# A change to a kernel

A Trainium2 kernel in raw Bass. Each change is traced through the code before it is run; then its result is given, and at the end why.

## The inputs

From the reference program:

~~~python
D_MODEL = 1024
BATCH = 1
SEQ = 256
DEPTH = 1
N_MEM = 256
MEM_HEADS = 4
MEM_HEAD_DIM = 128
MEM_WIDTH = MEM_HEADS * MEM_HEAD_DIM
GDN_HEADS = 4
GDN_HEAD_DIM = 128
GDN_WIDTH = GDN_HEADS * GDN_HEAD_DIM
GDN_CONV = 4
GDN_CHUNK = 64
CONV_WIDTH = 512
SHORT_CONV = 3
N_BRANCH = 3
N_EXPERTS = 32
TOP_K = 4
D_FF_EXPERT = 1024
SWIGLU_LIMIT = 7.0
SWIGLU_ALPHA = 1.702
MOE_BLOCK = 256
LN_EPS = 1e-5
RMS_EPS = 1e-6
DEEPNORM_ALPHA = (2 * DEPTH) ** 0.25
DEEPNORM_BETA = (8 * DEPTH) ** -0.25
IN_SPLIT_SIZES = (3 * GDN_WIDTH, GDN_HEADS, GDN_HEADS, GDN_WIDTH,
                  CONV_WIDTH, CONV_WIDTH, CONV_WIDTH, MEM_WIDTH, N_BRANCH * D_MODEL)
D_IN_PROJ = 3 * GDN_WIDTH + 2 * GDN_HEADS + GDN_WIDTH + 3 * CONV_WIDTH + MEM_WIDTH + N_BRANCH * D_MODEL
kernel_name = 'hybrid_gdn_shortconv_memxattn_moe_deepnorm'
_drawn_inputs = setup_inputs
def setup_inputs(seed: int = 0) -> dict:
    key = jax.random.key(seed)
    ks = jax.random.split(key, 24)
    f32 = jnp.float32
    L = DEPTH
    def nrm(k, shape, scale):
        return jax.random.normal(k, shape, f32) * scale
    dt = jnp.exp(jax.random.uniform(ks[7], (L, GDN_HEADS), f32, float(np.log(1e-3)), float(np.log(1e-1))))
    return {
        'x': nrm(ks[0], (BATCH, SEQ, D_MODEL), 1.0),
        'mem': nrm(ks[1], (BATCH, N_MEM, D_MODEL), 1.0),
        'ln0_g': 1.0 + nrm(ks[2], (D_MODEL,), 0.02),
        'ln0_b': nrm(ks[3], (D_MODEL,), 0.02),
        'w_in': nrm(ks[4], (L, D_MODEL, D_IN_PROJ), D_MODEL ** -0.5),
        'conv_qkv': nrm(ks[5], (L, GDN_CONV, 3 * GDN_WIDTH), GDN_CONV ** -0.5),
        'conv_mix': nrm(ks[6], (L, SHORT_CONV, CONV_WIDTH), SHORT_CONV ** -0.5),
        'a_log': jnp.log(jax.random.uniform(ks[8], (L, GDN_HEADS), f32, 1.0, 16.0)),
        'dt_bias': dt + jnp.log(-jnp.expm1(-dt)),
        'gdn_norm': 1.0 + nrm(ks[9], (L, GDN_HEAD_DIM), 0.02),
        'w_mem_kv': nrm(ks[10], (L, D_MODEL, 2 * MEM_WIDTH), D_MODEL ** -0.5),
        'w_br': nrm(ks[11], (L, N_BRANCH, GDN_WIDTH, D_MODEL), GDN_WIDTH ** -0.5),
        'w_o': nrm(ks[12], (L, D_MODEL, D_MODEL), DEEPNORM_BETA * D_MODEL ** -0.5),
        'ln1_g': 1.0 + nrm(ks[13], (L, D_MODEL), 0.02),
        'ln1_b': nrm(ks[14], (L, D_MODEL), 0.02),
        'w_router': nrm(ks[15], (L, D_MODEL, N_EXPERTS), D_MODEL ** -0.5),
        'b_router': nrm(ks[16], (L, N_EXPERTS), 0.01),
        'w_gate_up': nrm(ks[17], (L, N_EXPERTS, D_MODEL, 2 * D_FF_EXPERT), D_MODEL ** -0.5),
        'b_gate_up': nrm(ks[18], (L, N_EXPERTS, 2 * D_FF_EXPERT), 0.01),
        'w_down': nrm(ks[19], (L, N_EXPERTS, D_FF_EXPERT, D_MODEL), DEEPNORM_BETA * D_FF_EXPERT ** -0.5),
        'b_down': nrm(ks[20], (L, N_EXPERTS, D_MODEL), 0.01),
        'ln2_g': 1.0 + nrm(ks[21], (L, D_MODEL), 0.02),
        'ln2_b': nrm(ks[22], (L, D_MODEL), 0.02),
    }
def setup_inputs(seed=0):
    import zlib
    import numpy as np
    out = dict(_drawn_inputs(seed))
    spreads = {}
    factors = {'gdn_norm': 4.293,
     'b_router': 2.933,
     'b_gate_up': 8.0,
     'b_down': 8.0,
     'ln2_g': 2.751,
     'ln2_b': 2.828}
    for name, (base, spread) in spreads.items():
        noise = np.random.default_rng([zlib.crc32(name.encode()), seed]).standard_normal(out[name].shape)
        drawn = base * np.exp(spread * noise) if base else spread * noise
        out[name] = __import__('jax').numpy.asarray(drawn.astype(out[name].dtype))
    for name, factor in factors.items():
        out[name] = (out[name] * factor).astype(out[name].dtype)
    return out
~~~

## The kernel

This version passes the check below. Parts that the changes do not touch are left out, as marked.

~~~python
from contextlib import ExitStack
import concourse.bass as bass
from concourse import mybir
F32 = mybir.dt.float32
F32R = mybir.dt.float32r
I32 = mybir.dt.int32
U32 = mybir.dt.uint32
BF16 = mybir.dt.bfloat16
ALU = mybir.AluOpType
ACT = mybir.ActivationFunctionType
AX = mybir.AxisListType
P = 128
D = 1024
T = 256
NT = T // P
KD = D // P
H = 4
DH = 128
W = H * DH
NMEM = 256
CHUNK = 64
NPB = NT * H
LEVELS = 6
NE = 32
TOPK = 4
FF = 1024
CAP = 64
EXTRA = T * TOPK // CAP
ITEMS = NE + EXTRA + 1
SLOT = 4096
RAW = 3
PIECE = SLOT // 4
SPLITS = 3
EC = 6
RING = 10
ROUND = 5
ROUNDS = (NE - 2) // ROUND
assert ROUND * EC % RING == 0 and ROUNDS * ROUND == NE - 2
LN_EPS = 1e-5
RMS_EPS = 1e-6
ALPHA = 2 ** 0.25
LIMIT = 7.0
SWIGLU_ALPHA = 1.702
NOT_HERE = 1000.0
BIG = 1e30
C_QKV, C_AB = 0, 3 * W
C_Z = C_AB + 2 * H
C_XC, C_GB, C_GC, C_QM = C_Z + W, C_Z + 2 * W, C_Z + 3 * W, C_Z + 4 * W
C_GL = C_Z + 5 * W
MIXER_SLOTS = (
# ... lines 51 to 56 left out
N_MIX = len(MIXER_SLOTS)
GDN_STEPS = (
# ... lines 59 to 120 left out
SCHEDULE, PIECES_OF = mixer_schedule()
NOT_UNITS = ("g", "prep", "ln", "ya", "sum hi", "sum", "soft", "log decay")
UNITS = [s for s in SCHEDULE if s[0] not in NOT_UNITS]
BANKS = 3
def hybrid_layer(nc, x, mem, ln0_g, ln0_b, w_in, conv_qkv, conv_mix, a_log, dt_bias, gdn_norm,
                 w_mem_kv, w_br, w_o, ln1_g, ln1_b, w_router, b_router, w_gate_up, b_gate_up,
                 w_down, b_down, ln2_g, ln2_b, out):
    with ExitStack() as ctx:
        def sb(name, shape, dt=F32, scope=ctx):
            return scope.enter_context(nc.sbuf_tensor(name, shape, dt))
        def sem(name):
            return ctx.enter_context(nc.semaphore(name))
        ROW_MIX = 4 * 3 * H
        ROW_NORM = ROW_MIX + 3 * H
        ROW_G = ROW_NORM + 1
        ROW_B, N_ROWS = ROW_G + KD, ROW_G + 2 * KD
        ps = [ctx.enter_context(nc.psum_tensor(f"bank{n}", [P, 512], F32)) for n in range(8)]
        class Space:
            def __init__(self, tensor, size):
                self.tensor, self.size, self.used = tensor, size, 0
            def at(self, start, *shape):
                n = 1
                for k in shape:
                    n *= k
                assert start + n <= self.size, (start + n, self.size)
                a = self.tensor[:, start:start + n]
                if len(shape) == 2:
                    a = a.rearrange("p (a b) -> p a b", b=shape[1])
                return a
            def new(self, *shape):
                a, n = self.at(self.used, *shape), 1
                for k in shape:
                    n *= k
                self.used += n
                return a
# ... lines 156 to 165 left out
        before = sb("before", [P, P])
# ... lines 167 to 188 left out
        EARLY = 22000
        e = Space(sb("early", [P, EARLY], scope=early), EARLY)
        R = 1024
# ... lines 192 to 197 left out
        qT, kT, vT = qkvT[:, 0:H, :], qkvT[:, H:2 * H, :], qkvT[:, 2 * H:3 * H, :]
        kbe, vbeta = e.at(o_qkv + R, NPB, P), e.at(o_qkv + 2 * R, NPB, P)
        o_eb = e.used; expg = e.new(NPB, P)
        state, vnew = e.at(o_eb, H, DH), e.at(o_eb + W, H, DH)
        LT = e.new(NPB, P)
        kend = e.new(NPB, P)
# ... lines 204 to 206 left out
        decayT_o = e.used; decayT = e.new(NPB, P)
        yaT = e.at(decayT_o, H, T)
        o_gb = e.used; gb, xc = e.new(H, T), e.new(H, T)
        first_gates = e.at(o_gb, KD, T)
        upad_o = e.used; upad = e.new(H, T + 2)
        pT = e.at(upad_o, H, T)
        DEAD = e.used
        o_x = e.used; X, XT = e.new(NPB, P), e.new(NPB, P)
        lnp0 = e.at(o_x, 2, D)
        merged = e.at(o_x, KD, T)
        o_mem = e.used; mem_tok = e.new(NT, D)
        probs = e.at(o_mem, H, 2 * T).rearrange("p h (t m) -> p h t m", t=NT)
        gates = e.at(o_mem, KD, T)
        GATED = e.used
        act_hi, act_lo = (sb(n, [P, KD, T], F32R, early) for n in ("act_hi", "act_lo"))
        src_hi, src_lo = (sb(n, [P, KD, T], F32R, early) for n in ("src_hi", "src_lo"))
        w_ab, ab_rows = e.at(o_qkv + R, KD, 2 * H), e.at(o_qkv, T)
        w_hi, w_lo = (sb(n, [P, SPLITS, PIECE], F32R, early) for n in ("w_hi", "w_lo"))
        early.close()
        LATE = 36670
        l = Space(sb("late", [P, LATE]), LATE)
        first_slots = [l.new(SLOT) for _ in range(3)]
        bgu, bdown = l.new(2 * FF), l.new(D)
        lnp1 = l.new(2, D)
        assert l.used <= DEAD
        x_slotT = l.new(KD, CAP)
        up1, gate1 = l.new(512), l.new(512)
        h_tok = gate1
        slot_iota, part_iota, e_iota = l.new(P), l.new(P), l.new(NE)
        e_row, e_row_down = l.new(CAP), l.new(CAP)
        onehot, onehot_w = l.new(NT, CAP), l.new(NT, P)
        ranks, weights, ids = l.new(NT, ITEMS), l.new(NT, ITEMS), l.new(ITEMS)
        logits, el, mask = l.new(NT, NE), l.new(NT, NE), l.new(NT, NE)
        top_v, top_f, top_e = l.new(NT, 8), l.new(NT, 8), l.new(NT, 8)
        r_neg, r_sum, r_rec = l.new(NT), l.new(NT), l.new(NT)
        q16, sel, selb = l.new(EXTRA), l.new(EXTRA), l.new(EXTRA)
        cnt, ext, ext2 = l.new(1), l.new(1), l.new(1)
        assert l.used <= GATED, (l.used, GATED)
        hidT = lnp1[:, 0, 0:512].rearrange("p (a b) -> p a b", b=P)
        y_tok = lnp1[:, 0, 512:1024]
        scatter = lnp1[:, 1, 0:T]
        weightT = lnp1[:, 1, T:2 * T]
        sig1 = lnp1[:, 1, 512:1024]
        rankT = sig1[:, 0:T]
        late_slots = [l.new(SLOT) for _ in range(4)]
        x1T = l.at(l.used - KD * T, KD, T)
        RING_SLOTS = [raw[:, n, :] for n in range(RAW)] + first_slots + late_slots
        assert len(RING_SLOTS) == RING
# ... lines 255 to 260 left out
        lnp_in = [sem(f"lnp{n}_in") for n in range(3)]
        router_in, ebias_in = sem("router_in"), sem("ebias_in")
        piece_in = [sem(f"piece_in{n}") for n in range(4)]
        raw_in = [sem(f"raw_in{n}") for n in range(RAW)]
# ... lines 265 to 275 left out
        pool_chain, dve_chain, act_chain = sem("pool_chain"), sem("dve_chain"), sem("act_chain")
# ... lines 277 to 280 left out
        g_dve_scal, g_dve_sq = sem("g_dve_scal"), sem("g_dve_sq")
        att_max, att_p = sem("att_max"), sem("att_p")
        gate_used = sem("gate_used")
        yb_ready, yb_hi, yb_split = sem("yb_ready"), sem("yb_hi"), sem("yb_split")
        ya_ready, ya_hi, ya_split = sem("ya_ready"), sem("ya_hi"), sem("ya_split")
        sum_ready, sum_hi, sum_split = sem("sum_ready"), sem("sum_hi"), sem("sum_split")
        r_max, r_exp, r_mask, r_sel, r_cols, r_items = (sem(n) for n in (
            "r_max", "r_exp", "r_mask", "r_sel", "r_cols", "r_items"))
        moe_consts = sem("moe_consts")
        onehots, gathered, tokens_in = sem("onehots"), sem("gathered"), sem("tokens_in")
        chunks_used = sem("chunks_used")
        gu_done, gate_cut, sig_done, hid_done = sem("gu_done"), sem("gate_cut"), sem("sig_done"), sem("hid_done")
        up_cut, up_gate = sem("up_cut"), sem("up_gate")
        hid_turned, hid_copied = sem("hid_turned"), sem("hid_copied")
        down_done, y_copied = sem("down_done"), sem("y_copied")
        sc_turned, sc_copied, half_done = sem("sc_turned"), sem("sc_copied"), sem("half_done")
        half_out, out_stored = sem("half_out"), sem("out_stored")
        unit_at = {u: n for n, u in enumerate(UNITS)}
        def bank_of(u):
            return unit_at[u] % BANKS
        def turn_of(u):
            return unit_at[u] // BANKS + 1
        piece_end, joint = {}, 0
        for u in UNITS:
            for q in PIECES_OF.get(u, []):
                if len(PIECES_OF[u]) == 4 and q < PIECES_OF[u][3]:
                    joint += 1
                    piece_end[q] = (joint_piece, joint)
# ... lines 309 to 311 left out
        LO_ENGINE = ["dve" if q < 2 else "pool" if q % 2 == 0 or MIXER_SLOTS[q // 4][0] == "br" else "dve" for q in range(4 * N_MIX)]
        def lo_engine(q):
            return LO_ENGINE[q]
        def lo_count(q, who=None):
            return LO_ENGINE[:q + 1].count(who or LO_ENGINE[q])
        def piece_views(q):
            n, j = q // 4, q % 4
            kind = MIXER_SLOTS[n][0]
            flat, hi, lo = raw[:, n % RAW, :], w_hi[:, q % SPLITS, :], w_lo[:, q % SPLITS, :]
            if kind == "br":
                k, src = H, flat.rearrange("p (k n) -> p k n", k=H)[:, :, 2 * P * j:2 * P * (j + 1)]
            elif MIXER_SLOTS[n] == ("kv", W) or kind == "wo":
                k, src = 2, flat.rearrange("p (k n) -> p k n", k=KD)[:, 2 * j:2 * j + 2, :]
            else:
                k, src = KD, flat.rearrange("p (k n) -> p k n", k=KD)[:, :, P * j:P * (j + 1)]
            return src, hi.rearrange("p (k n) -> p k n", k=k), lo.rearrange("p (k n) -> p k n", k=k)
        def as_f32(a):
            return a.bitcast(F32)
        GP, GD, GA = {}, {}, {}
# ... lines 331 to 339 left out
        def act_gdn(act, name):
# ... lines 341 to 369 left out
            elif name.startswith("state"):
                c = int(name[5:])
                rows = slice(CHUNK * (c % 2), CHUNK * (c % 2) + CHUNK)
                act.wait_ge(g_pe, GP[name])
                a.copy(o_tok[rows, c // 2, :], ps[7][rows, :]).then_inc(g_act, 1)
            elif name == "olen":
                act.wait_ge(g_dve, GD["state3"] + 1)
                a.activation(o_rs, o_ss, ACT.Sqrt, bias=eps_rms[:, 0:1], scale=1.0 / DH).then_inc(g_act, 1)
        def nkcT_of(t):
            return nkcT[:, :, t * P:(t + 1) * P]
        def pt4(h):
            return pT[:, 2 * (h % 2):2 * (h % 2) + 2, :]
        def pe_gdn(pe, name):
            mm, tr = nc.tensor.matmul, nc.tensor.transpose
            def out4(n):
                return ps[4 + n // 4][:, (n % 4) * P:(n % 4 + 1) * P]
            def spread(a, t, n):
                return a[:, t, n:n + 1].broadcast_to([P, P])
            def chunk_T(a, p):
                return a[:, p % H, (p // H) * P:(p // H + 1) * P]
# ... lines 390 to 482 left out
        def dve_gdn(v, name, step):
            d = nc.vector
            def flat(a):
                return a.rearrange("p a b -> p (a b)")
# ... lines 487 to 533 left out
                def scaled(out, n, t, by):
                    by = by[:, t, :].rearrange("p (h a) -> p h a", a=1).broadcast_to([P, H, P])
                    return d.tensor_tensor(out[:, t * H:(t + 1) * H, :], ps[n][:, :].rearrange("p (h n) -> p h n", h=H), by, ALU.mult)
# ... lines 537 to 561 left out
            elif name.startswith("vnew"):
                c = int(name[4:])
                rows = slice(CHUNK * (c % 2), CHUNK * (c % 2) + CHUNK)
                v.wait_ge(g_pe, GP[name])
                d.tensor_copy(flat(vnew)[rows, :], ps[6][rows, :]).then_inc(g_dve, 1)
            elif name.startswith("state"):
                c = int(name[5:])
# ... lines 569 to 580 left out
            elif name == "olen":
                v.wait_ge(g_act, GA["state3"])
                of = o_tok.rearrange("p t (h n) -> p (t h) n", h=H)
                step(d.tensor_tensor(LT, of, of, ALU.mult))
                d.tensor_reduce(o_ss, LT, AX.X, ALU.add).then_inc(g_dve, 1)
                v.wait_ge(g_act, GA[name])
                step(d.reciprocal(o_rs, o_rs))
# ... lines 588 to 596 left out
        def wait_copied(eng, kind, count):
            units = [u for u in UNITS if u[0] == kind][:count]
            for b in range(BANKS):
                turns = [turn_of(u) for u in units if bank_of(u) == b]
                if turns:
                    eng.wait_ge(bank_free[b], max(turns))
        def prep_lo(eng, ops, q, who):
            if lo_engine(q) == who:
                src, hi, lo = piece_views(q)
                eng.wait_ge(split_hi, q + 1)
                ops.tensor_tensor(lo, src, as_f32(hi), ALU.subtract).then_inc(split_lo[who], 1)
# ... lines 608 to 623 left out
        def raw_spent(sp, n):
            for who in split_lo:
                sp.wait_ge(split_lo[who], lo_count(4 * n + 3, who))
        def chunk_dma(sp, c, gu, dn, dst, landed):
            if c < 4:
                src = gu[2 * P * c:2 * P * (c + 1), :].rearrange("(p k) n -> p (k n)", k=2)
            else:
                src = dn[4 * P * (c - 4):4 * P * (c - 3), :].rearrange("(p k) n -> p (k n)", k=4)
            sp.dma_start(dst, src).then_inc(landed, 16)
        RING_IN = raw_in + first_in + late_in
        MIXER_FILLS = [len(range(r or RAW, N_MIX, RAW)) if r < RAW else 0 for r in range(RING)]
        def ring_place(m, rounds=0):
            r = m % RING
            fill = m // RING + 1 + MIXER_FILLS[r]
            return RING_SLOTS[r], RING_IN[r], (rounds * (ROUND * EC // RING) + fill) * 16
        def item_places(i, rounds=0):
            return [ring_place(EC * i + c, rounds) for c in range(EC)]
        def further_places(i):
            return [(slot, landed, 16 * i + (count - 16 * (NE - 1))) for slot, landed, count in item_places(NE - 1)]
        def chunk_spent(eng, m, items=0):
            i, c = items + m // EC, m % EC
            if c == 3:
                eng.wait_ge(gu_done, i + 1)
            elif c == 5:
                eng.wait_ge(down_done, i + 1)
            else:
                eng.wait_ge(chunks_used, 4 * i + (c + 1 if c < 3 else 4))
        EARLY_CHUNKS = {15: 3, 16: 4, 17: 5}
        block = ctx.enter_context(nc.Block())
        @block.sync
        def _(sp):
            def bcast(dst, src, done):
                sp.dma_start(dst, src).then_inc(done, 16)
# ... lines 657 to 660 left out
            bcast(lnp0[:, 1, :], ln0_b.rearrange("(a d) -> a d", a=1).broadcast_to([P, D]), lnp_in[0])
            rows = small_rows
            sp.dma_start(rows[0:ROW_MIX, :], conv_qkv[0].rearrange("j (c p) -> (j c) p", p=P)).then_inc(rows_in, 16)
            sp.dma_start(rows[ROW_MIX:ROW_NORM, :], conv_mix[0].rearrange("j (c p) -> (j c) p", p=P)).then_inc(rows_in, 16)
            sp.dma_start(rows[ROW_NORM:ROW_G, :], gdn_norm).then_inc(rows_in, 16)
            sp.dma_start(rows[ROW_G:ROW_B, :], ln1_g[0].rearrange("(c p) -> c p", p=P)).then_inc(rows_in, 16)
            sp.dma_start(rows[ROW_B:N_ROWS, :], ln1_b[0].rearrange("(c p) -> c p", p=P)).then_inc(rows_in, 16)
            sp.dma_start(w_ab, w_in[0].rearrange("(k p) n -> p k n", p=P)[:, :, C_AB:C_AB + 2 * H]).then_inc(ab_in, 16)
            sp.dma_start(adt[:, 0, :], a_log.broadcast_to([P, H])).then_inc(adt_in, 16)
            sp.dma_start(adt[:, 1, :], dt_bias.broadcast_to([P, H])).then_inc(adt_in, 16)
            sp.dma_start(wr[:], w_router[0].rearrange("(k p) e -> p k e", p=P)).then_inc(router_in, 16)
            sp.dma_start(br_bc[:], b_router.broadcast_to([P, NE])).then_inc(router_in, 16)
            for n in range(1, N_MIX):
                slot_dma(sp, n)
                if n in EARLY_CHUNKS:
                    sp.wait_ge(ya_ready, 1)
                    c = EARLY_CHUNKS[n]
                    chunk_dma(sp, c, w_gate_up[0, 0], w_down[0, 0], *ring_place(c)[0:2])
            sp.wait_ge(ya_split, 1)
            sp.wait_ge(yb_split, 1)
            sp.dma_start(bgu[0:NE, :], b_gate_up[0]).then_inc(ebias_in, 16)
            sp.dma_start(bdown[0:NE, :], b_down[0]).then_inc(ebias_in, 16)
            bcast(lnp1[:, 0, :], ln1_g.broadcast_to([P, D]), lnp_in[1])
            bcast(lnp1[:, 1, :], ln1_b.broadcast_to([P, D]), lnp_in[1])
            for c in range(RAW):
                raw_spent(sp, N_MIX - RAW + (c - N_MIX) % RAW)
                chunk_dma(sp, c, w_gate_up[0, 0], w_down[0, 0], *ring_place(c)[0:2])
            sp.wait_ge(bank_full[bank_of(("wo", 1, 1))], turn_of(("wo", 1, 1)))
            for c in range(EC):
                if EC + c == RING - 1:
                    sp.wait_ge(bank_full[bank_of(("logits", 1))], turn_of(("logits", 1)))
                if EC + c >= RING:
                    chunk_spent(sp, EC + c - RING)
                chunk_dma(sp, c, w_gate_up[0, 1], w_down[0, 1], *ring_place(EC + c)[0:2])
            with sp.Fori(0, ROUNDS) as j:
                for u in range(ROUND):
                    ex = ROUND * j + (2 + u)
                    gu = w_gate_up[0, bass.ds(ex, 1), :, :].rearrange("e d f -> (e d) f")
                    dn = w_down[0, bass.ds(ex, 1), :, :].rearrange("e d f -> (e d) f")
                    for c in range(EC):
                        m = EC * (2 + u) + c
# ... lines 702 to 723 left out
        def _(pool):
            chain = [0]
            def step(ins):
                chain[0] += 1
                ins.then_inc(pool_chain, 1)
                pool.wait_ge(pool_chain, chain[0])
            eng = nc.gpsimd
            step(eng.memset(ones[:], 1.0))
            eng.affine_select(out=ident[:], in_=ones[:], pattern=[[-1, P]], compare_op=ALU.is_equal,
                              fill=0.0, base=0, channel_multiplier=1).then_inc(consts, 1)
            eng.memset(eps_ln, LN_EPS)
            eng.memset(eps_rms, RMS_EPS).then_inc(consts, 1)
            eng.memset(qkv_pad[:, :, 0:3], 0.0)
            eng.memset(upad[:, :, 0:2], 0.0).then_inc(pads, 1)
            def masks():
# ... lines 739 to 749 left out
                step(eng.tensor_copy(block_ones[:], blocks[:, LEVELS, :]))
                step(eng.affine_select(out=block_upper[:], in_=block_ones[:], pattern=[[1, P]],
                                       compare_op=ALU.is_ge, fill=0.0, base=0, channel_multiplier=-1))
                step(eng.tensor_scalar(negmask[:], block_upper[:], -1.0, BIG, ALU.add, ALU.mult))
                for n in range(LEVELS):
                    step(eng.tensor_tensor(level_mask[:, n, :], blocks[:, n + 1, :], blocks[:, n, :], ALU.subtract))
                for n in range(LEVELS):
                    ins = eng.affine_select(out=level_mask[:, n, :], in_=level_mask[:, n, :], pattern=[[1, P]],
                                            compare_op=ALU.is_gt, fill=0.0, base=0, channel_multiplier=-1)
                ins.then_inc(consts, 1)
            masks()
            MASK_LEVEL = {("g", "tokens"): 0}
# ... lines 762 to 766 left out
                    n = MASK_LEVEL[s]
                    if n == 0:
                        pool.wait_ge(g_dve, GD["scores"])
                    if n >= 2:
                        pool.wait_ge(g_pe, GP[f"lx{n - 2}"])
                    if n == 2:
                        pool.wait_ge(g_dve, GD["lx0"])
                    m = level_mask[:, n:n + 1, :].broadcast_to([P, NPB, P])
                    eng.tensor_tensor(LTs[n % 2], LT, m, ALU.mult).then_inc(g_pool, 1)
            pool.wait_ge(sum_split, KD)
            eng.iota(slot_iota.rearrange("p (a b) -> p a b", b=CAP), pattern=[[0, 2], [1, CAP]], base=0,
                     channel_multiplier=0, allow_small_or_imprecise_dtypes=True)
            eng.iota(part_iota, pattern=[[0, P]], base=0, channel_multiplier=1,
                     allow_small_or_imprecise_dtypes=True)
            eng.iota(e_iota, pattern=[[1, NE]], base=0, channel_multiplier=0,
                     allow_small_or_imprecise_dtypes=True)
            eng.memset(ranks, NOT_HERE)
            eng.memset(weights, 0.0)
            eng.memset(ids, 0.0).then_inc(moe_consts, 1)
            pool.wait_ge(lnp_in[1], 32)
            for t in range(NT):
                pool.wait_ge(bank_full[bank_of(("x1T", t, 1))], turn_of(("x1T", t, 1)))
                step(eng.tensor_tensor(hx[:, t, :], hx[:, t, :], lnp1[:, 0, :], ALU.mult))
                eng.tensor_tensor(hx[:, t, :], hx[:, t, :], lnp1[:, 1, :], ALU.add).then_inc(x1_ready, 1)
        @block.scalar
        def _(act):
            chain = [0]
            a = nc.scalar
            def step(ins):
                chain[0] += 1
                ins.then_inc(act_chain, 1)
                act.wait_ge(act_chain, chain[0])
            def ln_root_of(n, t):
                act.wait_ge(ln_var, NT * n + t + 1)
                a.activation(ln_std[:, t:t + 1], ln_mv[:, t, 1:2], ACT.Sqrt, bias=eps_ln[:, 0:1]).then_inc(ln_root, 1)
            def bank(u, n=T):
                return ps[bank_of(u)][:, 0:n]
            def silu(n):
                act.wait_ge(conv_done, n + 1)
                a.activation(qkvT[:, n, :], qkvT[:, n, :], ACT.Silu).then_inc(silu_done, 1)
# ... lines 807 to 909 left out
            def item(i):
                act.wait_ge(gate_cut, i + 1)
                a.activation(sig1, gate1, ACT.Sigmoid, scale=SWIGLU_ALPHA).then_inc(sig_done, 1)
                act.wait_ge(hid_turned, i + 1)
                a.copy(hidT.rearrange("p a b -> p (a b)"), ps[3][:, :]).then_inc(hid_copied, 1)
                act.wait_ge(down_done, i + 1)
                a.copy(y_tok[0:64, :], ps[3][0:64, :]).then_inc(y_copied, 1)
# ... lines 917 to 924 left out
        def _(pe):
            mm = nc.tensor.matmul
            tr = nc.tensor.transpose
            def piece(q):
                pe.wait_ge(split_lo[lo_engine(q)], lo_count(q))
                _, hi, lo = piece_views(q)
                return hi, lo
            def three(o, l_hi, l_lo, r_hi, r_lo, start, stop):
                mm(o, l_hi, r_hi, start=start, stop=False)
                mm(o, l_hi, r_lo, start=False, stop=False)
                return mm(o, l_lo, r_hi, start=False, stop=stop)
            def project(s, rhs_hi, rhs_lo, c=0, nk=KD):
                hi, lo = piece(PIECES_OF[s][-1])
                for k in range(nk):
                    ins = three(ps[bank_of(s)][:, 0:T], hi[:, k, c * P:(c + 1) * P], lo[:, k, c * P:(c + 1) * P],
                                rhs_hi[:, k, :], rhs_lo[:, k, :], k == 0, k == nk - 1)
                ins.then_inc(bank_full[bank_of(s)], 1)
            def project_rows(s, lhs_hi, lhs_lo, sums=False):
                both = [s, s[:-1] + (1,)]
                for j, q in enumerate(PIECES_OF[s]):
# ... lines 945 to 958 left out
            def residual(t):
                for c in range(2):
                    mm(ps[4 + 2 * t + c][:, :], alpha_ident[:], hx[:, t, c * 512:(c + 1) * 512],
                       start=True, stop=True, skip_group_check=True)
            def keep_warm(n):
                for _ in range(n):
                    mm(ps[7][:, 0:P], ident[:], ident[:], start=True, stop=True)
            pe.wait_ge(consts, 1)
            for s in SCHEDULE:
# ... lines 968 to 1053 left out
                elif kind == "rank":
# ... lines 1055 to 1057 left out
                    mm(bk[:, 0:NE], before[:], mask[:, 0, :], start=True, stop=True)
                    mm(bk[:, NE:2 * NE], ones[:], mask[:, 0, :], start=True, stop=False)
                    mm(bk[:, NE:2 * NE], before[:], mask[:, 1, :], start=False, stop=True)
                    for t in range(NT):
                        ins = mm(bk[0:NE, 2 * NE:2 * NE + 1], mask[:, t, :], ones[:, 0:1], start=(t == 0), stop=(t == 1))
                    ins.then_inc(bank_full[b], 1)
            def gather(first=0, last=KD):
                for k in range(first, last):
                    for t in range(NT):
                        own = hx[:, t, 2 * P * (k // 2) + k % 2:2 * P * (k // 2 + 1):2]
                        ins = mm(ps[0][:, k * CAP:(k + 1) * CAP], own, onehot[:, t, :],
                                 start=(t == 0), stop=(t == NT - 1))
                if last == KD:
                    ins.then_inc(gathered, 1)
            def bias(which=(0, 1)):
                for bk, at in [((ps[1], 0), (ps[2], FF))[n] for n in which]:
                    for c in range(2):
                        mm(bk[64 * c:64 * c + 64, :], e_row[0:NE, :], bgu[0:NE, at + 512 * c:at + 512 * (c + 1)],
                           start=True, stop=False)
            def gate_up(i, places, amid=True):
                pe.wait_ge(tokens_in, i + 1)
                if amid:
                    bias()
                for q in range(4):
                    slot, landed, count = places[q]
                    pe.wait_ge(landed, count)
                    w = slot.rearrange("p (k n) -> p k n", k=2)
                    for kk in range(2):
                        k = 2 * q + kk
                        for bk, at in ((ps[1], 0), (ps[2], FF)):
                            for c in range(2):
                                ins = mm(bk[64 * c:64 * c + 64, :], x_slotT[:, k, :],
                                         w[:, kk, at + 512 * c:at + 512 * (c + 1)], start=False, stop=(k == KD - 1))
                    ins.then_inc(chunks_used if q < 3 else gu_done, 1)
                    if amid and q == 0:
                        turn_scatter(i - 1)
                    if amid and q == 1:
                        pe.wait_ge(onehots, i + 2)
                        gather(0, 2)
                    if amid and q == 2:
                        gather(2, 6)
            def turn_hidden(i):
                pe.wait_ge(hid_done, i + 1)
                for c in range(4):
                    ins = tr(ps[3][:, c * P:(c + 1) * P], h_tok[:, c:4 * P:4], ident[:])
                ins.then_inc(hid_turned, 1)
            def down(i, places):
                pe.wait_ge(hid_copied, i + 1)
                for c in range(2):
                    mm(ps[3][64 * c:64 * c + 64, :], e_row_down[0:NE, :], bdown[0:NE, c * 512:(c + 1) * 512],
                       start=True, stop=False)
                for q in range(2):
                    slot, landed, count = places[4 + q]
                    pe.wait_ge(landed, count)
                    w = slot.rearrange("p (k n) -> p k n", k=4)
                    for kk in range(4):
                        for c in range(2):
                            ins = mm(ps[3][64 * c:64 * c + 64, :], hidT[:, kk, 64 * q:64 * q + 64],
                                     w[:, kk, c * 512:(c + 1) * 512], start=False, stop=(q == 1 and kk == 3))
                    ins.then_inc(chunks_used if q < 1 else down_done, 1)
            def turn_scatter(i):
                pe.wait_ge(y_copied, 2 * i + 2)
                for t in range(NT):
                    ins = tr(ps[3][:, t * P:(t + 1) * P], onehot_w[:, t, :], ident[:])
                ins.then_inc(sc_turned, 1)
            def scatter_tile(t, done=None):
                for c in range(2):
                    ins = mm(ps[4 + 2 * t + c][:, :], scatter[64 * c:64 * c + 64, t * P:(t + 1) * P],
                             y_tok[64 * c:64 * c + 64, :], start=False, stop=True, skip_group_check=True)
                    if done is not None:
                        ins.then_inc(done, 1)
            def scatter_add(i):
                pe.wait_ge(sc_copied, i + 1)
                for t in range(NT):
                    scatter_tile(t)
            pe.wait_ge(bank_free[bank_of(("rank", 0))], turn_of(("rank", 0)))
            keep_warm(6)
            pe.wait_ge(onehots, 1)
            pe.wait_ge(x1_ready, 2)
            pe.wait_ge(ebias_in, 32)
            gather(0, 3)
            bias((0,))
            gather(3, 6)
            bias((1,))
            gather(6, KD)
            gate_up(0, item_places(0), amid=False)
            pe.wait_ge(onehots, 2)
            gather()
            for t in range(NT):
                tr(ps[7][0:NE, t * P:(t + 1) * P], ranks[:, t, 0:NE], ident[:])
            for t in range(NT):
                ins = tr(ps[7][0:NE, T + t * P:T + (t + 1) * P], weights[:, t, 0:NE], ident[:])
# ... lines 1150 to 1154 left out
            pe.wait_ge(r_sel, 1)
            for t in range(NT):
                o = ps[6][:, t * EXTRA:(t + 1) * EXTRA]
                mm(o, rankT[0:NE, t * P:(t + 1) * P], sel[0:NE, :], start=True, stop=False)
                mm(o, ones[0:NE, :], selb[0:NE, :], start=False, stop=True)
            for t in range(NT):
                mm(ps[6][:, (2 + t) * EXTRA:(3 + t) * EXTRA], weightT[0:NE, t * P:(t + 1) * P], sel[0:NE, :],
                   start=True, stop=True)
            mm(ps[6][:, 4 * EXTRA:5 * EXTRA], part_iota[0:NE, :], sel[0:NE, :], start=True,
               stop=True).then_inc(r_cols, 1)
            pe.wait_ge(r_items, 1)
            residual(1)
            n_items = pe.value_load(count_i[0:1, 0:1], min_val=NE, max_val=NE + EXTRA)
            def item(i, places):
                gate_up(i, places)
                scatter_add(i - 1)
                turn_hidden(i)
                gather(6, KD)
                down(i, places)
            with pe.Fori(0, ROUNDS) as j:
                for u in range(ROUND):
                    item(ROUND * j + (1 + u), item_places(1 + u, j))
            with pe.Fori(NE - 1, n_items) as i:
                item(i, further_places(i))
            pe.wait_ge(tokens_in, n_items + 1)
# ... lines 1180 to 1187 left out
        def _(v):
            d = nc.vector
            chain = [0]
            def step(ins):
                chain[0] += 1
                ins.then_inc(dve_chain, 1)
                v.wait_ge(dve_chain, chain[0])
            def half_stats(t, c):
                return d.bn_stats(ln_stats[t][c], hx[:, t, 512 * c:512 * c + 512])
            def normalise(n, t, params=None):
                xt = hx[:, t, :]
                both = tiny.at(12 * t, 12)
# ... lines 1200 to 1213 left out
            for s in SCHEDULE:
# ... lines 1215 to 1266 left out
                def full():
                    v.wait_ge(bank_full[bank_of(s)], turn_of(s))
# ... lines 1269 to 1302 left out
                elif kind == "abT":
# ... lines 1304 to 1310 left out
                    step(d.tensor_scalar(t_a, pre_g, -1.0, None, ALU.mult))
                    d.tensor_tensor(t_b, t_a, pre_g, ALU.min).then_inc(ab_dve, 1)
                    step(d.tensor_scalar(t_c, pre_g, 0.0, None, ALU.max))
                elif kind == "gc":
# ... lines 1315 to 1335 left out
                elif kind == "score":
                    full()
                    h = s[1]
                    step(d.tensor_reduce(s_max[:, h, :], bk[:, :].rearrange("p (t m) -> p t m", t=NT), AX.X, ALU.max))
                    d.tensor_scalar(s_neg[:, h, :], s_max[:, h, :], -DH ** -0.5, None, ALU.mult).then_inc(att_max, 1)
                elif kind == "br":
                    full()
# ... lines 1343 to 1347 left out
                    else:
                        gt = gates[:, c, :]
                        d.tensor_tensor(gt, bk[:, 0:T], gt, ALU.mult).then_inc(free, 1)
                        v.wait_ge(free, turn_of(s))
                        d.tensor_tensor(m, m, gt, ALU.add).then_inc(gate_used if b == 1 else sum_ready, 1)
                elif kind == "wo":
                    full()
                    n, t = s[1:]
                    o = hx[:, t, 512 * n:512 * n + 512]
                    d.scalar_tensor_tensor(out=o, in0=o, scalar=ALPHA, in1=bk[:, :], op0=ALU.mult, op1=ALU.add).then_inc(free, 1)
                    v.wait_ge(free, turn_of(s))
                    step(half_stats(t, n))
# ... lines 1360 to 1367 left out
                elif kind == "logits":
# ... lines 1369 to 1372 left out
                    full()
                    d.tensor_tensor(logits[:, t, :], bk[:, 0:NE], br_bc[:], ALU.add).then_inc(free, 1)
                    v.wait_ge(free, turn_of(s))
                    step(d.max(top_v[:, t, :], logits[:, t, :]))
                    step(d.max_index(top_i[:, t, :], top_v[:, t, :], logits[:, t, :]))
                    d.tensor_scalar(r_neg[:, t:t + 1], top_v[:, t, 0:1], -1.0, None, ALU.mult).then_inc(r_max, 1)
                    step(d.tensor_copy(top_f[:, t, :], top_i[:, t, :]))
                    step(d.tensor_scalar(mask[:, t, :], e_iota, top_f[:, t, 0:1], None, ALU.is_equal))
                    for k in range(1, TOPK):
                        ins = d.scalar_tensor_tensor(out=mask[:, t, :], in0=e_iota, scalar=top_f[:, t, k:k + 1],
                                                     in1=mask[:, t, :], op0=ALU.is_equal, op1=ALU.add)
                        if k < TOPK - 1 or t == 0:
                            step(ins)
                    if t == 1:
# ... lines 1387 to 1390 left out
                        for u in range(NT):
                            step(d.scalar_tensor_tensor(out=weights[:, u, 0:NE], in0=el[:, u, :], scalar=r_rec[:, u:u + 1],
                                                        in1=mask[:, u, :], op0=ALU.mult, op1=ALU.mult))
                        step(d.tensor_copy(ids[:, 0:NE], e_iota))
                elif kind == "rank":
                    full()
                    for t in range(NT):
                        step(d.scalar_tensor_tensor(out=ranks[:, t, 0:NE], in0=mask[:, t, :], scalar=-NOT_HERE,
                                                    in1=bk[:, t * NE:(t + 1) * NE], op0=ALU.mult, op1=ALU.add))
                    step(d.tensor_scalar(ranks[:, :, 0:NE], ranks[:, :, 0:NE], NOT_HERE, None, ALU.add))
                    d.tensor_copy(cnt[0:NE, :], bk[0:NE, 2 * NE:2 * NE + 1]).then_inc(free, 1)
                    v.wait_ge(free, turn_of(s))
            def expert_row(i, row=e_row):
                return d.tensor_scalar(row[0:NE, :], part_iota[0:NE, 0:CAP], ids[0:NE, bass.ds(i, 1)], None, ALU.is_equal)
            def one_hots(i):
                for t in range(NT):
                    ins = d.tensor_scalar(onehot[:, t, :], slot_iota[:, 0:CAP], ranks[:, t, bass.ds(i, 1)], None, ALU.is_equal)
                ins.then_inc(onehots, 1)
            def weighted_one_hots(i):
                for t in range(NT):
                    d.tensor_scalar(onehot_w[:, t, :], slot_iota, ranks[:, t, bass.ds(i, 1)],
                                    weights[:, t, bass.ds(i, 1)], ALU.is_equal, ALU.mult)
            def copy_tokens():
                d.tensor_copy(x_slotT.rearrange("p a b -> p (a b)"), ps[0][:, :]).then_inc(tokens_in, 1)
            def hidden(i):
                v.wait_ge(gu_done, i + 1)
                d.tensor_scalar(gate1, ps[1][:, :], LIMIT, None, ALU.min).then_inc(gate_cut, 1)
                d.tensor_scalar(up1, ps[2][:, :], LIMIT, -LIMIT, ALU.min, ALU.max).then_inc(up_cut, 1)
                v.wait_ge(up_cut, i + 1)
                v.wait_ge(gate_cut, i + 1)
                d.scalar_tensor_tensor(out=up1, in0=up1, scalar=1.0, in1=gate1, op0=ALU.add, op1=ALU.mult).then_inc(up_gate, 1)
                v.wait_ge(up_gate, i + 1)
                expert_row(i, e_row_down)
                v.wait_ge(sig_done, i + 1)
                d.tensor_tensor(h_tok, up1, sig1, ALU.mult).then_inc(hid_done, 1)
            def copy_y(i):
                v.wait_ge(down_done, i + 1)
                d.tensor_copy(y_tok[64:128, :], ps[3][64:128, :]).then_inc(y_copied, 1)
            def copy_scatter(i):
                v.wait_ge(sc_turned, i + 1)
                d.tensor_copy(scatter, ps[3][:, 0:T]).then_inc(sc_copied, 1)
            expert_row(0)
            one_hots(0)
            v.wait_ge(gathered, 1)
            copy_tokens()
            step(d.tensor_scalar(ext[0:NE, :], cnt[0:NE, :], float(CAP), None, ALU.is_gt))
            for b in (2, 3):
                step(d.tensor_scalar(ext2[0:NE, :], cnt[0:NE, :], float(CAP * b), None, ALU.is_gt))
                step(d.tensor_tensor(ext[0:NE, :], ext[0:NE, :], ext2[0:NE, :], ALU.add))
            one_hots(1)
            weighted_one_hots(0)
            hidden(0)
            expert_row(1)
            v.wait_ge(gathered, 2)
            copy_tokens()
            v.wait_ge(r_cols, 2)
            step(d.tensor_copy(rankT[0:NE, :], ps[7][0:NE, 0:T]))
            step(d.tensor_copy(weightT[0:NE, :], ps[7][0:NE, T:2 * T]))
            step(d.tensor_scalar(q16[0:NE, :], e_iota[0:NE, 0:EXTRA], ps[6][0:NE, 0:1], None, ALU.subtract))
            step(d.tensor_scalar(sel[0:NE, :], q16[0:NE, :], ext[0:NE, :], None, ALU.is_lt))
            step(d.scalar_tensor_tensor(out=sel[0:NE, :], in0=q16[0:NE, :], scalar=0.0, in1=sel[0:NE, :],
                                        op0=ALU.is_ge, op1=ALU.mult))
            step(d.tensor_scalar(q16[0:NE, :], q16[0:NE, :], 1.0, -float(CAP), ALU.add, ALU.mult))
            step(d.tensor_tensor(selb[0:NE, :], q16[0:NE, :], sel[0:NE, :], ALU.mult))
            d.tensor_scalar(count_i[0:1, :], ps[6][0:1, 1:2], float(NE), None, ALU.add).then_inc(r_sel, 1)
            v.wait_ge(r_cols, 3)
            step(d.tensor_copy(ranks[:, :, NE:NE + EXTRA], ps[6][:, 0:2 * EXTRA].rearrange("p (t n) -> p t n", t=NT)))
            step(d.tensor_copy(weights[:, :, NE:NE + EXTRA], ps[6][:, 2 * EXTRA:4 * EXTRA].rearrange("p (t n) -> p t n", t=NT)))
            step(d.tensor_copy(ids[:, NE:NE + EXTRA], ps[6][:, 4 * EXTRA:5 * EXTRA]))
            d.tensor_copy(ids_i[0:1, :], ids[0:1, :]).then_inc(r_items, 1)
            v.wait_ge(r_items, 1)
            copy_y(0)
# ... lines 1463 to 1475 left out
            for t in range(NT):
# ... lines 1477 to 1479 left out
                step(ins)
                d.bn_aggr(ln_mv[:, t, :], tiny.at(12 * t, 12)).then_inc(ln_var, 1)
            for t in range(NT):
                v.wait_ge(ln_var, NT * 2 + t + 1)
                v.wait_ge(ln_root, NT * 2 + t + 1)
                step(d.reciprocal(ln_rstd[:, t:t + 1], ln_std[:, t:t + 1]))
                for c in range(2):
# ... lines 1487 to 1489 left out
                    d.scalar_tensor_tensor(out=o, in0=o, scalar=ln_rstd[:, t:t + 1],
                                           in1=lnp2[:, 1, 512 * c:512 * c + 512], op0=ALU.mult, op1=ALU.add).then_inc(half_out, 1)
_INS = ['x', 'mem', 'ln0_g', 'ln0_b', 'w_in', 'conv_qkv', 'conv_mix', 'a_log', 'dt_bias', 'gdn_norm',
        'w_mem_kv', 'w_br', 'w_o', 'ln1_g', 'ln1_b', 'w_router', 'b_router', 'w_gate_up', 'b_gate_up',
        'w_down', 'b_down', 'ln2_g', 'ln2_b']
_OUTS = [((1, T, D), 'float32')]
def kernel(**inputs):
# ... lines 1497 to 1502 left out
    for name in _INS:
        a = _np.ascontiguousarray(inputs[name])
        arrays[f"in_{name}_dram"] = a
        args.append(nc.dram_tensor(f"in_{name}_dram", a.shape, _mybir.dt.from_np(a.dtype), kind="ExternalInput").ap())
    for i, (shape, dtype) in enumerate(_OUTS):
        dt = _mybir.dt.from_np(_np.dtype(dtype))
        args.append(nc.dram_tensor(f"out_{i}_dram", shape, dt, kind="ExternalOutput").ap())
# ... lines 1510 to 1513 left out
~~~

## The check

Each version is built for the chip and then run in the instruction-level simulator with its race detector on. The run must end, and the outputs must be finite and agree with the reference within bounds. A version can fail by a data race, a semaphore race, a deadlock, NaN or inf, wrong values, a read of memory that it has not written, or a refusal by the build. The simulator fills memory that was never written with NaN and refuses most reads of bytes that still belong to an earlier tile. The race detector takes semaphore waits and drains, with what follows from them, as order. Queue order serves between TensorE's matmuls and transposes, except in the row-tile case below; on another engine it does not order a compute instruction's write after an earlier compute instruction's read, whatever the distance. It also counts as data races, when nothing orders them, two engines on one PSUM bank and 32-partition quadrant, reads included; two matmuls from different row tiles of one tiling mode into one bank and quadrant; and two Pool instructions in which different Q7 cores both read or both write the same 16 partitions, the cores being counted from each operand's start partition. A wait on an engine's compute instruction covers its earlier compute instructions. Most reads of SBUF or PSUM bytes last written under another tensor's name are refused, padding included.

## Change 1, to the kernel above

~~~diff
--- before.py
+++ after.py
@@ -226,14 +226,14 @@
         LATE = 36670
         l = Space(sb("late", [P, LATE]), LATE)
         first_slots = [l.new(SLOT) for _ in range(3)]
-        bgu, bdown = l.new(2 * FF), l.new(D)
+        bgu, bdown = l.new(FF), l.new(D)
         lnp1 = l.new(2, D)
         assert l.used <= DEAD
         x_slotT = l.new(KD, CAP)
         up1, gate1 = l.new(512), l.new(512)
         h_tok = gate1
         slot_iota, part_iota, e_iota = l.new(P), l.new(P), l.new(NE)
-        e_row, e_row_down = l.new(CAP), l.new(CAP)
+        e_row = l.new(CAP)
         onehot, onehot_w = l.new(NT, CAP), l.new(NT, P)
         ranks, weights, ids = l.new(NT, ITEMS), l.new(NT, ITEMS), l.new(ITEMS)
         logits, el, mask = l.new(NT, NE), l.new(NT, NE), l.new(NT, NE)
@@ -290,7 +290,7 @@
         onehots, gathered, tokens_in = sem("onehots"), sem("gathered"), sem("tokens_in")
         chunks_used = sem("chunks_used")
         gu_done, gate_cut, sig_done, hid_done = sem("gu_done"), sem("gate_cut"), sem("sig_done"), sem("hid_done")
-        up_cut, up_gate = sem("up_cut"), sem("up_gate")
+        gate_done, gate_sig, up_cut = sem("gate_done"), sem("gate_sig"), sem("up_cut")
         hid_turned, hid_copied = sem("hid_turned"), sem("hid_copied")
         down_done, y_copied = sem("down_done"), sem("y_copied")
         sc_turned, sc_copied, half_done = sem("sc_turned"), sem("sc_copied"), sem("half_done")
@@ -678,7 +678,8 @@
                     chunk_dma(sp, c, w_gate_up[0, 0], w_down[0, 0], *ring_place(c)[0:2])
             sp.wait_ge(ya_split, 1)
             sp.wait_ge(yb_split, 1)
-            sp.dma_start(bgu[0:NE, :], b_gate_up[0]).then_inc(ebias_in, 16)
+            for r in range(2):
+                sp.dma_start(bgu[NE * r:NE * (r + 1), :], b_gate_up[0, :, FF * r:FF * (r + 1)]).then_inc(ebias_in, 16)
             sp.dma_start(bdown[0:NE, :], b_down[0]).then_inc(ebias_in, 16)
             bcast(lnp1[:, 0, :], ln1_g.broadcast_to([P, D]), lnp_in[1])
             bcast(lnp1[:, 1, :], ln1_b.broadcast_to([P, D]), lnp_in[1])
@@ -776,8 +777,9 @@
             pool.wait_ge(sum_split, KD)
             eng.iota(slot_iota.rearrange("p (a b) -> p a b", b=CAP), pattern=[[0, 2], [1, CAP]], base=0,
                      channel_multiplier=0, allow_small_or_imprecise_dtypes=True)
-            eng.iota(part_iota, pattern=[[0, P]], base=0, channel_multiplier=1,
-                     allow_small_or_imprecise_dtypes=True)
+            step(eng.iota(part_iota, pattern=[[0, P]], base=0, channel_multiplier=1,
+                          allow_small_or_imprecise_dtypes=True))
+            step(eng.tensor_scalar(part_iota[NE:2 * NE, :], part_iota[NE:2 * NE, :], float(-NE), None, ALU.add))
             eng.iota(e_iota, pattern=[[1, NE]], base=0, channel_multiplier=0,
                      allow_small_or_imprecise_dtypes=True)
             eng.memset(ranks, NOT_HERE)
@@ -1070,9 +1072,10 @@
                 if last == KD:
                     ins.then_inc(gathered, 1)
             def bias(which=(0, 1)):
-                for bk, at in [((ps[1], 0), (ps[2], FF))[n] for n in which]:
-                    for c in range(2):
-                        mm(bk[64 * c:64 * c + 64, :], e_row[0:NE, :], bgu[0:NE, at + 512 * c:at + 512 * (c + 1)],
+                for c in range(2):
+                    for n in which:
+                        rows = slice(NE * n, NE * (n + 1))
+                        mm(ps[1 + n][64 * c:64 * c + 64, :], e_row[rows, :], bgu[rows, 512 * c:512 * (c + 1)],
                            start=True, stop=False)
             def gate_up(i, places, amid=True):
                 pe.wait_ge(tokens_in, i + 1)
@@ -1082,12 +1085,14 @@
                     slot, landed, count = places[q]
                     pe.wait_ge(landed, count)
                     w = slot.rearrange("p (k n) -> p k n", k=2)
-                    for kk in range(2):
-                        k = 2 * q + kk
-                        for bk, at in ((ps[1], 0), (ps[2], FF)):
+                    for at, bk in ((0, ps[1]), (FF, ps[2])):
+                        for kk in range(2):
+                            k = 2 * q + kk
                             for c in range(2):
                                 ins = mm(bk[64 * c:64 * c + 64, :], x_slotT[:, k, :],
                                          w[:, kk, at + 512 * c:at + 512 * (c + 1)], start=False, stop=(k == KD - 1))
+                        if q == 3 and at == 0:
+                            ins.then_inc(gate_done, 1)
                     ins.then_inc(chunks_used if q < 3 else gu_done, 1)
                     if amid and q == 0:
                         turn_scatter(i - 1)
@@ -1103,9 +1108,6 @@
                 ins.then_inc(hid_turned, 1)
             def down(i, places):
                 pe.wait_ge(hid_copied, i + 1)
-                for c in range(2):
-                    mm(ps[3][64 * c:64 * c + 64, :], e_row_down[0:NE, :], bdown[0:NE, c * 512:(c + 1) * 512],
-                       start=True, stop=False)
                 for q in range(2):
                     slot, landed, count = places[4 + q]
                     pe.wait_ge(landed, count)
@@ -1113,7 +1115,8 @@
                     for kk in range(4):
                         for c in range(2):
                             ins = mm(ps[3][64 * c:64 * c + 64, :], hidT[:, kk, 64 * q:64 * q + 64],
-                                     w[:, kk, c * 512:(c + 1) * 512], start=False, stop=(q == 1 and kk == 3))
+                                     w[:, kk, c * 512:(c + 1) * 512], start=(q == 0 and kk == 0),
+                                     stop=(q == 1 and kk == 3))
                     ins.then_inc(chunks_used if q < 1 else down_done, 1)
             def turn_scatter(i):
                 pe.wait_ge(y_copied, 2 * i + 2)
@@ -1134,7 +1137,7 @@
             keep_warm(6)
             pe.wait_ge(onehots, 1)
             pe.wait_ge(x1_ready, 2)
-            pe.wait_ge(ebias_in, 32)
+            pe.wait_ge(ebias_in, 48)
             gather(0, 3)
             bias((0,))
             gather(3, 6)
@@ -1164,6 +1167,10 @@
                stop=True).then_inc(r_cols, 1)
             pe.wait_ge(r_items, 1)
             residual(1)
+            for t in range(NT):
+                for c in range(2):
+                    mm(ps[4 + 2 * t + c][:, :], weightT[0:NE, t * P:(t + 1) * P], bdown[0:NE, 512 * c:512 * (c + 1)],
+                       start=False, stop=True, skip_group_check=True)
             n_items = pe.value_load(count_i[0:1, 0:1], min_val=NE, max_val=NE + EXTRA)
             def item(i, places):
                 gate_up(i, places)
@@ -1400,8 +1407,9 @@
                     step(d.tensor_scalar(ranks[:, :, 0:NE], ranks[:, :, 0:NE], NOT_HERE, None, ALU.add))
                     d.tensor_copy(cnt[0:NE, :], bk[0:NE, 2 * NE:2 * NE + 1]).then_inc(free, 1)
                     v.wait_ge(free, turn_of(s))
-            def expert_row(i, row=e_row):
-                return d.tensor_scalar(row[0:NE, :], part_iota[0:NE, 0:CAP], ids[0:NE, bass.ds(i, 1)], None, ALU.is_equal)
+            def expert_row(i):
+                return d.tensor_scalar(e_row[0:2 * NE, :], part_iota[0:2 * NE, 0:CAP], ids[0:2 * NE, bass.ds(i, 1)], None,
+                                       ALU.is_equal)
             def one_hots(i):
                 for t in range(NT):
                     ins = d.tensor_scalar(onehot[:, t, :], slot_iota[:, 0:CAP], ranks[:, t, bass.ds(i, 1)], None, ALU.is_equal)
@@ -1413,16 +1421,15 @@
             def copy_tokens():
                 d.tensor_copy(x_slotT.rearrange("p a b -> p (a b)"), ps[0][:, :]).then_inc(tokens_in, 1)
             def hidden(i):
+                v.wait_ge(gate_done, i + 1)
+                d.tensor_scalar(gate1, ps[1][:, :], LIMIT, None, ALU.min).then_inc(gate_cut, 1)
+                v.wait_ge(sig_done, i + 1)
+                d.tensor_tensor(gate1, gate1, sig1, ALU.mult).then_inc(gate_sig, 1)
                 v.wait_ge(gu_done, i + 1)
-                d.tensor_scalar(gate1, ps[1][:, :], LIMIT, None, ALU.min).then_inc(gate_cut, 1)
                 d.tensor_scalar(up1, ps[2][:, :], LIMIT, -LIMIT, ALU.min, ALU.max).then_inc(up_cut, 1)
+                v.wait_ge(gate_sig, i + 1)
                 v.wait_ge(up_cut, i + 1)
-                v.wait_ge(gate_cut, i + 1)
-                d.scalar_tensor_tensor(out=up1, in0=up1, scalar=1.0, in1=gate1, op0=ALU.add, op1=ALU.mult).then_inc(up_gate, 1)
-                v.wait_ge(up_gate, i + 1)
-                expert_row(i, e_row_down)
-                v.wait_ge(sig_done, i + 1)
-                d.tensor_tensor(h_tok, up1, sig1, ALU.mult).then_inc(hid_done, 1)
+                d.scalar_tensor_tensor(out=h_tok, in0=up1, scalar=1.0, in1=gate1, op0=ALU.add, op1=ALU.mult).then_inc(hid_done, 1)
             def copy_y(i):
                 v.wait_ge(down_done, i + 1)
                 d.tensor_copy(y_tok[64:128, :], ps[3][64:128, :]).then_inc(y_copied, 1)
~~~

### Trace

1. Hunks in order.
- `bgu` shrinks to FF and `e_row_down` goes; every later `late` buffer moves.
- `up_gate` goes; `gate_done` and `gate_sig` come.
- `bgu` is loaded by two DMAs, on partitions 0:32 and 32:64.
- Pool subtracts 32 from `part_iota[32:64]`.
- `bias` takes rows 32n for bank 1+n.
- `gate_up` runs gate before up within a chunk and increments `gate_done`.
- `down` loses its bias matmuls and starts on its first product.
- The `ebias_in` wait becomes 48.
- Four matmuls add `weightT` times `bdown` into banks 4 to 7.
- `expert_row` writes 64 rows.
- `hidden` is reordered.

2. Layout in words. `first_slots` 0..12288, `bgu` ..13312, `bdown` ..14336, `lnp1` ..16384 (was 15360..17408), `x_slotT` ..16896, `up1` ..17408, `gate1` ..17920, iotas ..18208, `e_row` ..18272, one-hots ..18656, ranks/weights/ids ..18901, the rest ..19198. The four late slots end at 35582; the old end was 36670, exactly `LATE`. Space falls by 1088, and both asserts get easier.

3. Does the shift lay a late write over live early bytes? The old `assert l.used <= DEAD` held at 17408, and `DEAD + 4096 = GATED <= 22000` gives DEAD in 17408..17904. `lnp1` now takes 14336..15360 on all partitions, where the `bdown` load used partitions 0:32 at the same place on the sync queue, after `ya_split` and `yb_split`. The printed early views `yaT`, `gb` and `first_gates` there span all partitions, so a live access to them would also have met the old `bdown` write. The same holds for `bgu` rows 32:64 at 12288..13312. Lines 192 to 197 and 204 to 206 are left out.

4. Pool's constants now start at 17920, in `merged` (DEAD..DEAD+2048). `pool.wait_ge(sum_split, KD)` stands before the first iota, so the sum has been split. `logits` and `mask` move from 19989 to 18901, also into `merged`. DVE writes them behind `full()` on a logits bank, which follows the "wo" matmuls and so the split sum.

5. Late slot 6 starts at 19198 instead of 20286, reaching the tail of `merged` and more of `gates`. Its DMA follows the wait on `bank_full` of ("wo",1,1), whose matmuls need the summed branches. This settles those reads.

6. `x1T` moves from 34622 to 33534. With `early` at 22000 and four 2048-word tensors, `w_hi` is 30192..33264 and `w_lo` 33264..36336. `x1T` now touches w_lo pieces 0, 1 and 270 words of piece 2. Is a piece still being read by the last "wo"? The copy into `x1T` comes from PE transposes that follow those matmuls on PE, whose matmuls complete in order. Slot 9 is 31486..35582, contains `x1T` entirely, and its DMA still waits for ("logits", 1).

7. Biases. The three DMAs give 48 and PE waits for 48, the full total, so partial increments cannot satisfy it. `bgu[32:64]` holds the up half. `part_iota[32:64]` becomes 0..31; a `step` wait stands before and after the subtraction, which answers the Q7 core change from starting at partition 32. DVE and PE read `part_iota` later. The matmul `part_iota[0:NE, :]` sees unchanged rows.

8. `expert_row` reads `ids[0:64]`: Pool's memset and `ids[:, 0:NE]` / `ids[:, NE:NE + EXTRA]` cover all partitions. The bias operands both start at partition 32n. Bank 1 gets row tile 0 only, bank 2 row tile 1 only, and the following products have K=128, another mode. Neither bank sees two row tiles of one mode.

9. Does `e_row` get overwritten while PE reads it? `expert_row(1)` follows `hidden(0)`, which still waits `gu_done` 1, after bias 0. The loop body for DVE (1463 to 1475) is left out and not altered.

10. `gate_done`: at q=3, at=0, the last `ins` is k=7, c=1, the final write of bank 1. DVE then reads bank 1 while PE writes bank 2: separate banks. No PE wait lies between, so DVE cannot block it. Item 0: `gate_done` 1, `gate_cut` 1, ACT gives `sig_done` 1, product gives `gate_sig` 1, `gu_done` 1, `up_cut` 1, `hid_done` 1. Item 5 uses 6 throughout; the last item i uses i+1.

11. `gate1 * sig1` overwrites `gate1` after `sig_done`, so ACT's read is over, and ACT had waited on `gate_cut`, which covers the DVE read-after-write. The last operation waits `gate_sig` and `up_cut`. ACT's next write of `sig1` waits for the next `gate_cut`, issued after DVE waited `gate_sig`.

12. `h_tok` is `gate1`. In item i+1 the min writes it after `gate_done` i+2; PE ran `turn_hidden(i)` earlier, itself behind `hid_done` i+1. That also orders `up1` against the previous read. Bank 1 is rewritten by the next bias, likewise after `hid_done`. For item 0 the call to `turn_hidden` is in the left-out lines 1150 to 1154.

13. `down`: c=0 starts quadrants 0 and 1, c=1 quadrants 2 and 3; as the Trainium skill's PSUM page says, `first_mm` clears only the bank times the quadrants written. Every 64-row half starts once at q=0, kk=0, then accumulates. Behind `hid_copied`, ACT has finished reading bank 3.

14. The down bias. Old: each slot got `b_down[e]` times its weight. New: sum over e of `weightT[e, t]` times `bdown[e]`, once per token. Extra items reuse the same experts and slots beyond 64, so columns 0:NE already hold each pair once. `weightT` is lnp1 row 1, words 256..512, untouched by `scatter` (0..256) and `sig1` (512..1024). DVE wrote it before `r_sel`, which PE awaited.

15. Banks 6 and 7 were read by DVE before `r_items`; PE waits for that, then `residual(1)` starts them. Is bank 4/5 seeded? `residual(0)` is not printed, yet the first `scatter_tile` adds with start=False in the loop right after these lines, so the seed must lie earlier on PE. The K=32 tile at row 0 differs in mode from the 64-row scatter tiles.

16. Arithmetic: (up+1)·(gate·sigmoid) equals the old product apart from rounding. `bgu` is not read with an FF offset any more. `lnp2`'s definition is left out, so its bytes cannot be checked.

17. Weighing: no printed line shows a fault. The riskiest new access is DVE's read of bank 1 and rewrite of `gate1` before the up half ends; `gate_done` on the last gate matmul and `sig_done` close it. The shifted overlays and the unseen `lnp2` keep some doubt. The forecast is a pass.

Verdict before the run: it passes the check (chance of passing: 85 in 100).

### Result

The version passed the check. It also gave the right result on a Trainium2 chip.

## Why change 1 passed

A near version failed with a data race:

~~~text
RaceCondition: Serialization hazard (Pool instruction with Q7 core 0 writing SBUF partitions 32-47 then Pool instruction with Q7 core 2 writing SBUF partitions 32-47): the earlier instruction is Pool instruction #98 and engine Pool is only synchronized with Pool instructions through #97 when the current instruction issues; two Q7 cores both reading, or both writing, the same 16 SBUF partitions at the same time can corrupt data and hang the Pool engine (seen on trn2 hardware). Make the Pool engine wait for the earlier instruction's completion before it issues the current one.
Earlier instruction:
[cut]
~~~

From that version to this one:

~~~diff
--- before.py
+++ after.py
@@ -780,5 +780,5 @@
             step(eng.iota(part_iota, pattern=[[0, P]], base=0, channel_multiplier=1,
                           allow_small_or_imprecise_dtypes=True))
-            eng.tensor_scalar(part_iota[NE:2 * NE, :], part_iota[NE:2 * NE, :], float(-NE), None, ALU.add)
+            step(eng.tensor_scalar(part_iota[NE:2 * NE, :], part_iota[NE:2 * NE, :], float(-NE), None, ALU.add))
             eng.iota(e_iota, pattern=[[1, NE]], base=0, channel_multiplier=0,
                      allow_small_or_imprecise_dtypes=True)
~~~

The easiest place to break was the new Pool line that rewrites `part_iota[NE:2 * NE, :]`. Its operands start at partition 32, so Q7 core 0 serves partitions 32-47. The iotas around it start at partition 0, where core 2 serves those partitions.

Both sides therefore need a completion wait. `step(eng.iota(part_iota, ...` orders the iota before the subtraction. `step(eng.tensor_scalar(part_iota[NE:2 * NE, :], ...` orders the subtraction before the next Pool instruction.

The near version lacked only the second `step`. Its message has core 0 writing partitions 32-47 in Pool #98, then core 2 writing the same partitions, with Pool synchronized only through #97. #98 is likely the subtraction and the later instruction likely the `e_iota` iota; the message does not print either name. The two write different buffers, so the conflict is over partitions and cores, not bytes.

That rule comes from the message and the stated check. The Trainium skill's GPSIMD page adds that consecutive Pool instructions are not a barrier between cores.

Elsewhere, `gate_done` sits on the last gate matmul and covers DVE's early read of bank 1, while the up half writes bank 2. `weightT` times `bdown` supplies each weighted down bias once.

The trace in hindsight. The forecast was right. Step 7 decided it: "a `step` wait stands before and after the subtraction", tied to the core change at partition 32. It named the source of the hazard but not the later writer, likely the `e_iota` iota. Step 17 ranked bank 1 as the greater risk, which steps 10 and 11 close.

The recount gives 19198 for the small buffers, 35582 for the late end, 1088 words saved, and 270 words of `w_lo` piece 2 under `x1T`.

Steps 3, 12, 15 and 16 leaned on left-out lines: the early layout, the first `turn_hidden`, `residual(0)` and `lnp2`. The pass settles these for the simulator; on the chip only the right result is known.

To carry over. When a Pool instruction is added whose operands start at a partition other than 0, map its Q7 cores from that start and check for a completion wait against both the Pool instruction before it and the one after it, even where the buffers differ.
